# A change to a kernel

A Trainium2 kernel in raw Bass. Each change is traced through the code before it is run; then its result is given, and at the end why.

## The inputs

From the reference program:

~~~python
D_MODEL = 2048
BATCH = 1
SEQ = 256
DEPTH = 1
CTX_LEN = 256
GRID_W = 64
GLA_HEADS = 4
GLA_V_WIDTH = D_MODEL // 2
GLA_K_WIDTH = GLA_V_WIDTH // 2
GLA_HEAD_K = GLA_K_WIDTH // GLA_HEADS
GLA_HEAD_V = GLA_V_WIDTH // GLA_HEADS
GLA_GATE_RANK = 16
GLA_GATE_TEMP = 16.0
GLA_CHUNK = 64
HY_WIDTH = D_MODEL // 2
HY_EMB_DIM = 33
HY_FILTER_HIDDEN = 64
HY_N_INNER = 2
HY_FAST_DECAY = 0.3
HY_SLOW_DECAY = 1.5
HY_DECAY_TARGET = 1e-2
FFN_HIDDEN = ((8 * D_MODEL // 3 + 255) // 256) * 256
NORM_EPS = 1e-6
IN_SIZES = (GLA_K_WIDTH, GLA_K_WIDTH, GLA_V_WIDTH, GLA_GATE_RANK, GLA_GATE_RANK,
            GLA_V_WIDTH, 3 * HY_WIDTH, 2 * D_MODEL)
IN_WIDTH = sum(IN_SIZES)
IN_OFFSETS = tuple(sum(IN_SIZES[:i + 1]) for i in range(len(IN_SIZES) - 1))
CTX_COL_START = IN_SIZES[0]
CTX_COL_END = sum(IN_SIZES[:5])
kernel_name = "hybrid_gla_hyena_dit_layer"
~~~

The reference program's inputs, by name, type and shape:

~~~text
x: float32 [1, 256, 2048]
c: float32 [1, 2048]
ctx: float32 [1, 256, 2048]
c_ctx: float32 [2048]
w_ada: float32 [1, 2048, 12288]
b_ada: float32 [1, 12288]
norm_pre_mix: float32 [1, 2048]
norm_post_mix: float32 [1, 2048]
norm_pre_ffn: float32 [1, 2048]
norm_post_ffn: float32 [1, 2048]
w_in: float32 [1, 2048, 10272]
gla_wg_f: float32 [1, 16, 512]
gla_bg_f: float32 [1, 512]
gla_wg_b: float32 [1, 16, 512]
gla_bg_b: float32 [1, 512]
gla_norm: float32 [1, 256]
hy_short_w: float32 [1, 3, 3072]
hy_short_b: float32 [1, 3072]
hy_emb_w: float32 [1, 33, 64]
hy_emb_b: float32 [1, 64]
hy_mlp_w: float32 [1, 2, 64, 64]
hy_mlp_b: float32 [1, 2, 64]
hy_freq: float32 [1, 3, 64]
hy_out_w: float32 [1, 64, 2048]
hy_skip: float32 [1, 1024]
p_gla: float32 [1, 1024, 2048]
p_hy: float32 [1, 1024, 2048]
w_out: float32 [1, 2048, 2048]
ffn_gate: float32 [1, 2048, 5632]
ffn_up: float32 [1, 2048, 5632]
ffn_down: float32 [1, 5632, 2048]
~~~

## The kernel

This version passes the check below. Parts that the changes do not touch are left out, as marked.

~~~python
import math
from contextlib import ExitStack
import numpy as np
import concourse.bass as bass
from concourse import mybir
D, SEQ, CTX = 2048, 256, 256
HEADS, DK, DV, RANK = 4, 128, 256, 16
KW_, VW_ = HEADS * DK, HEADS * DV
CHUNK, TEMP = 64, 16.0
HY, EMB, HID = 1024, 33, 64
FFN = 5632
EPS = 1e-6
P = 128
KD = D // P
# ... lines 15 to 18 left out
K_ID, K_ONE, K_TRI, K_TRC, K_REL, K_FWD = 0, 128, 256, 640, 896, 1408
K_SEL = K_FWD + 512
K_END = K_SEL + 32
def layer(nc, x, c, ctxt, c_ctx, w_ada, b_ada, n_pre_mix, n_post_mix, n_pre_ffn, n_post_ffn, w_in,
# ... lines 23 to 27 left out
    MUL, ADD, SUB = ALU.mult, ALU.add, ALU.subtract
    es = ExitStack()
    with es:
        def sem(name):
            return es.enter_context(nc.semaphore(name))
        KB = 1024
        O_RAW, O_HI, O_A2, O_ACC, O_GB = 0, 32 * KB, 48 * KB, 56 * KB, 64 * KB
        O_HX, O_RC, O_M, O_C = 72 * KB, 104 * KB, 136 * KB, 192 * KB
# ... lines 36 to 40 left out
        es.enter_context(nc.sbuf_tensor("arena", [P, ARENA], u8))
        BASE = nc.sbuf_base - ARENA
        def at(name, off, shape, dt=f32):
            return nc.alloc_sbuf_tensor_at(name, shape, dt, offset=BASE + off)
# ... lines 45 to 49 left out
        hi_end = at("hi_end", O_M + 16 * KB, [P, 2, 1024], f32r)
        a2raw = at("a2raw", O_A2, [P, 2, 1024])
        acc = at("acc", O_ACC, [P, D])
        grow = at("grow", O_GB, [P, D])
        hxc = at("hxc", O_HX, [P, 2, KD, 512], f32r)
        hx, hc = hxc[:, 0], hxc[:, 1]
        ada_raw = [at(f"ada_raw{i}", O_M + o * KB, [P, 4, 512]) for i, o in enumerate((0, 8, 48))]
# ... lines 57 to 64 left out
        toks = at("toks", O_M + 16 * KB, [P, 4, D])
# ... lines 66 to 72 left out
        junk = at("junk", O_GB, [P, D])
        junkc = at("junkc", O_HX + 16 * KB, [P, D])
        acck2 = at("acck2", O_M + 52 * KB, [P, 1024])
# ... lines 76 to 82 left out
        kk2 = at("kk2", O_M, [P, 2, 2, HY])
        kl = at("kl", O_M + 16 * KB, [P, 2, KW_])
        vl = at("vl", O_M + 20 * KB, [P, 2, VW_])
        kc = at("kc", O_M + 28 * KB, [P, 2, KW_])
        lr = at("lr", O_M + 32 * KB, [P, 512])
        qt = at("qt", O_M + 36 * KB, [P, HEADS, SEQ])
        vc = at("vc", O_M + 40 * KB, [P, 2, VW_])
        g = at("g", O_M + 40 * KB, [P, 8, SEQ])
        lac = at("lac", O_M + 48 * KB, [P, 2, 1024])
        otok = at("otok", O_M + 48 * KB, [P, 2, HEADS, DV])
        ot = at("ot", O_M + 48 * KB, [P, 8, SEQ])
# ... lines 94 to 96 left out
        s0 = at("s0", O_RC + 8 * KB, [P, 8, DV])
        ks = at("ks", O_RC + 16 * KB, [P, 2, 2, KW_])
        kt = at("kt", O_RC + 24 * KB, [P, HEADS, SEQ])
        osq = at("osq", O_RC + 28 * KB, [P, 2, DV])
        lac_h = at("lac_h", O_RC + 16 * KB, [P, 2, 1024], f32r)
        lac_l = at("lac_l", O_M + 48 * KB, [P, 2, 1024], f32r)
        la_h = at("la_h", O_RC + 24 * KB, [P, 2, 1024], f32r)
        la_l = at("la_l", O_M + 8 * KB, [P, 2, 1024], f32r)
        tri_r = at("tri_r", O_GB, [P, 5, P], f32r)
        t_a = at("t_a", O_M, [P, 2, 1024])
        t_b = at("t_b", O_M + 8 * KB, [P, 2, 1024])
        ex = at("ex", O_M, [P, 2, 2, 2, P])
        qq = at("qq", O_M + 4 * KB, [P, 2, 2, 2, P])
        sn = at("sn", O_M + 8 * KB, [P, 2, 3, DV])
        sm = at("sm", O_M + 14 * KB, [P, 2, 2, P])
        em = at("em", O_GB, [P, 2, 2, P])
        kh = at("kh", O_GB + 2 * KB, [P, 2, 2, P])
        sx = at("sx", O_GB + 4 * KB, [P, 2, P])
        zc = at("zc", O_GB + 6 * KB, [P, 2, SEQ])
        u_ = at("u", O_M + 28 * KB, [P, 8, SEQ])
        x0 = at("x0", O_M + 20 * KB, [P, 8, SEQ])
        ut = at("ut", O_RC + 16 * KB, [P, 2, HY])
        yhy = at("yhy", O_M + 40 * KB, [P, 8, SEQ])
        inv = at("inv", O_M + 16 * KB, [P, 2, SEQ])
        tf = at("tf", O_GB, [P, 4, 512])
        ab = at("ab", O_RC + 24 * KB, [P, 2, 2, 512])
        kb = at("kb", O_RC + 12 * KB, [P, 2, 512])
        mg = at("mg", O_RC, [P, 32, SEQ])
        ohl = at("ohl", O_M, [P, 8, 512], f32r)
        yhl = at("yhl", O_M + 20 * KB, [P, 8, 512], f32r)
        mer = at("mer", O_HX, [P, KD, 512], f32r)
        evh = at("evh", O_M + 36 * KB, [P, 2, SEQ])
        pa = at("pa", O_M + 38 * KB, [P, 2, SEQ])
        pb = at("pb", O_M + 40 * KB, [P, 2, SEQ])
        evc = at("evc", O_EVC, [P, 2, SEQ])
        x1 = at("x1", O_RC, [P, 2, D])
        xn = at("xn", O_M, [P, 2, D])
        yt = at("yt", O_M + 16 * KB, [P, 2, D])
        evt2 = at("evt2", O_M + 36 * KB, [P, 4, SEQ])
# ... lines 136 to 141 stand in the diff
        hs = at("hs", O_RC + 16 * KB, [P, 4, 512], f32r)
        yo = at("yo", O_HX, [P, 2, D])
        junk2 = at("junk2", O_M, [P, 2, D])
        cp = at("cp", O_C, [P, K_END])
        col1 = at("col1", O_COL, [P, P])
        col2 = at("col2", O_COL + 512, [P, 112])
        modc = at("modc", O_COL + 960, [P, 6, KD])
        csp = at("csp", O_CS, [P, KD, 32])
        cs = csp[:].rearrange("p k a -> p a k")[:, 0:2, :]
        modb = at("modb", O_MB, [P, 3, 2, KD])
        st = at("st", O_COL + 1472, [P, 40])
        eps = at("eps", O_COL + 1632, [P, 1])
        ident = cp[:, K_ID:K_ID + P]
        ones = cp[:, K_ONE:K_ONE + P]
# ... lines 156 to 163 left out
        ps = es.enter_context(nc.psum_tensor("ps", [P, 4096], f32))
        def bank(b, n=1):
            return ps[:, 512 * b:512 * (b + n)]
# ... lines 167 to 191 left out
        a2_done, s_sum, s_shift = sem("a2_done"), sem("s_sum"), sem("s_shift")
        s_wgz, s_kks, s_kkl, s_inv = sem("s_wgz"), [sem(f"s_kks{i}") for i in range(2)], [sem(f"s_kkl{i}") for i in range(2)], sem("s_inv")
        s_row = [sem(f"s_row{i}") for i in range(4)]
        s_x1 = sem("s_x1")
        j_act, j_dve, j_pe = sem("j_act"), sem("j_dve"), sem("j_pe")
        j_cols, j_mod, j_x, w_half = sem("j_cols"), sem("j_mod"), sem("j_x"), sem("w_half")
        j_xn0 = sem("j_xn0")
        j_sum, j_xn, w_sq = sem("j_sum"), sem("j_xn"), sem("w_sq")
        n_pe, n_act, n_dve = sem("n_pe"), sem("n_act"), sem("n_dve")
        f_act, f_add, f_up = sem("f_act"), sem("f_add"), sem("f_up")
        g_silu, s_hi, s_lo = sem("g_silu"), sem("s_hi"), sem("s_lo")
        f_silu, f_dve, s_grow = sem("f_silu"), sem("f_dve"), sem("s_grow")
        hs_hi, hs_lo = sem("hs_hi"), sem("hs_lo")
        e_act, e_dve = sem("e_act"), sem("e_dve")
# ... lines 206 to 212 stand in the diff
                  + [("mg", i, 4) for i in range(16)] + [("p", i, 4) for i in range(8)]
                  + [("w", i, 16) for i in range(2)])
        UNITS = [(None, "kv", u % 3, u // 3, False) for u in range(NKV)]
        UNITS += [(n, kind, i, q, q == cnt - 1) for n, (kind, i, cnt) in enumerate(GROUPS)
                  for q in range(cnt)]
        NM = len(UNITS)
        NG = FFN // 256
        NF = 8 * NG
        LAG = 3
        N_GRP = {kind: [n for n, gr in enumerate(GROUPS) if gr[0] == kind] for kind, _, _ in GROUPS}
        def last_unit(n):
            return NKV + sum(cnt for _, _, cnt in GROUPS[:n + 1]) - 1
        def unit_done(eng, u):
# ... lines 226 to 236 left out
            kind, i, _ = GROUPS[n]
            if kind in ("p", "w"):
                return 4 * (i % 2)
            return 4 + 2 * (n % 2)
        STEPS = [("lrsum", 0, 25, "apd"), ("decay", 1, 27, "pa"), ("dexp", 1, 28, "a"),
                 ("dln", 1, 29, "ad"), ("dcut", 1, 30, "ad"), ("ctxw", 0, 33, "pad"), ("ctxs", 0, 36, "pa"),
                 ("decay", 0, 37, "pa"), ("dexp", 0, 38, "a"), ("dln", 0, 39, "ad"),
                 ("dcut", 0, 40, "ad"), ("kstate", 0, 43, "pad"), ("kturn", 0, 45, "pad")]
        for h in range(HEADS):
            STEPS += [("cum", h, 46 + 8 * h, "pad"), ("score", h, 49 + 8 * h, "pd"),
                      ("mix", h, 52 + 8 * h, "pa")]
        STEPS += [("osum", 0, 79, "ad"), ("oturn", 0, 83, "pd"), ("uturn", 0, 86, "pa")]
        for i in range(2):
# ... lines 250 to 258 stand in the diff
            return [n for n, s in enumerate(STEPS) if s[2] == u]
        def upto(table, engine, n):
            return sum(engine in s[-1] for s in table[:n + 1])
        def enter_step(eng, me, table, sems, n):
            order = table[n][-1]
            k = order.index(me)
            for e in (order[:k] if k else "pda"):
                v = upto(table, e, n if k else n - 1)
                if v and (k or e != me):
                    eng.wait_ge(sems[e], v)
        NW = 6
        IN_HI_W = [NM - 2, NM - 1, NM, NM + 1]
        def high_of(uu):
            return hi_w[:, IN_HI_W.index(uu), :] if uu in IN_HI_W else hi[:, uu % 4, :]
        RESULTS = [(0, 0, 1024), (0, 1024, D), (1, 0, 1024), (1, 1024, 1536), (1, 1536, D)]
# ... lines 274 to 283 left out
        def a2_part(a):
# ... lines 285 to 290 left out
            return chunk, half, r // 2, a2raw[:, a % 2, :], acc[:, 1024 * half:1024 * (half + 1)]
        def a2_at(u):
            return [NKS + a for a, v in enumerate(A2_AT) if v == u]
        START = [("turn", 0, "pda"), ("turn", 1, "pd")]
# ... lines 295 to 340 left out
        def _(sp):
            sp.dma_start(toks[:, 0:2, :], x.rearrange("(t p) n -> p t n", p=P)).then_inc(s_x, 16)
            ada = w_ada[:, 0:2 * D].rearrange("(k p) (c n) -> p k c n", p=P, c=2)
# ... lines 344 to 352 left out
            def weight_load(uu):
                if NKV + 5 <= uu < NKV + RING:
                    sp.wait_ge(a2_done, NKS)
# ... lines 356 to 423 left out
        def _(pool):
            for v, r0, nr in ((b_ada[:, 0:2 * D], 32, 32), (b_ada[:, 3 * D:5 * D], 64, 32),
# ... lines 426 to 429 left out
            def a2_load(a):
                if a >= 2:
                    pool.wait_ge(a2_done, a - 1)
                chunk, half, k, dst, _ = a2_part(a)
                c0 = D * chunk + 1024 * half
# ... lines 435 to 459 left out
            for e in "pda":
                pool.wait_ge(x_sem[e], upto(STEPS, e, stepno("mix", HEADS - 1)))
# ... lines 462 to 471 left out
            pool.wait_ge(x_sem["d"], upto(STEPS, "d", stepno("gsum", 1)))
            pool.dma_start(grow[:], b_ada[:, 2 * D:3 * D].broadcast_to([P, D])).then_inc(s_row[0], 16)
            for a in range(57, 60):
                a2_load(a)
            pool.wait_ge(x_sem["p"], upto(STEPS, "p", stepno("red")))
            pool.dma_start(acc[:], n_post_mix.broadcast_to([P, D])).then_inc(s_row[1], 16)
# ... lines 478 to 487 left out
            pool.dma_start(grow[:], b_ada[:, 5 * D:6 * D].broadcast_to([P, D])).then_inc(s_row[2], 16)
# ... lines 489 to 491 left out
            pool.dma_start(acc[:], n_post_ffn.broadcast_to([P, D])).then_inc(s_row[3], 16)
        @block.scalar
        def _(act):
            mine = [0]
            def link(ins):
                mine[0] += 1
                ins.then_inc(c_act, 1)
                act.wait_ge(c_act, mine[0])
# ... lines 500 to 518 left out
            def start_step(name, i=0):
# ... lines 520 to 525 left out
                else:
                    rows_ = slice(0, P if i else HID)
# ... lines 528 to 536 left out
            def rms(s_):
                nc.scalar.activation(st[:, 4 + 2 * s_:6 + 2 * s_], st[:, 2 * s_:2 * s_ + 2], ACT.Sqrt,
                                     bias=eps[:, 0:1], scale=1.0 / D).then_inc(s_rms, 1)
            def ready(func):
                nc.scalar.activation(st[:, 39:40], eps[:, 0:1], func)
            def kv_copy(idx):
                g_, s_, t = piece(0, idx)
                act.wait_ge(kv_pe, idx + 1)
                nc.scalar.activation(kvp[:, 11 - (4 * g_ + 2 * s_ + t), :], bank(idx % 4), ACT.Copy
                                     ).then_inc(kv_ev0, 1)
            def cut_high(uu):
# ... lines 548 to 552 left out
                nc.scalar.activation(high_of(uu), raw[:, slot_of(uu), :], ACT.Copy
                                     ).then_inc(hi_done, 1)
            def rows(b):
# ... lines 556 to 558 left out
                nc.scalar.activation(modrow[:], bank(6), ACT.Copy).then_inc(ada_rows, 1)
# ... lines 560 to 578 left out
            def spectrum(m):
                act.wait_ge(spec_pe, m + 1)
                i, k, half = m // 4, m // 2 % 2, m % 2
                nc.scalar.activation(kk[:, i, k, 512 * half:512 * (half + 1)], bank(7), ACT.Copy
# ... lines 583 to 591 left out
            rows(0)
# ... lines 593 to 615 left out
            rows(1)
# ... lines 617 to 623 left out
            for b in range(1, NB):
# ... lines 625 to 630 left out
                if b < NB - 1:
                    rows(b + 1)
# ... lines 633 to 643 left out
            def evac(n):
# ... lines 645 to 655 left out
                else:
                    if n:
                        act.wait_ge(ev_dve, n)
                    if kind == "p":
                        nc.scalar.activation(evh[:], halves(b + 2, 1), ACT.Copy)
                    nc.scalar.activation(evc[:], halves(b, 1), ACT.Copy).then_inc(ev_act, 1)
# ... lines 662 to 666 left out
            def step(n):
                name, i, _, order = STEPS[n]
                enter_step(act, "a", STEPS, x_sem, n)
                done = x_sem["a"]
                flat_a = t_a[:].rearrange("p a n -> p (a n)")
                if name == "lrsum":
                    act.wait_ge(kv_pe, 12 * (NB - 1) + LR_LAST + 2)
                    nc.scalar.activation(lrq[:], bank(7), ACT.Copy).then_inc(done, 1)
                elif name == "decay":
                    nc.scalar.activation(flat_a, bank(0, 4), ACT.Abs).then_inc(done, 1)
                elif name == "dexp":
                    act.wait_ge(done, upto(STEPS, "a", n - 1))
                    nc.scalar.activation(flat_a, flat_a, ACT.Exp, scale=-1.0).then_inc(done, 1)
                elif name == "dln":
                    act.wait_ge(done, upto(STEPS, "a", n - 1))
                    nc.scalar.activation(flat_a, flat_a, ACT.Ln, bias=1.0).then_inc(done, 1)
                elif name == "dcut":
                    if i:
                        act.wait_ge(s_tri, 16)
                        nc.scalar.activation(tri_r[:].rearrange("p a n -> p (a n)"),
# ... lines 687 to 692 stand in the diff
                    nc.scalar.activation(s0[:].rearrange("p a n -> p (a n)"), bank(0, 4), ACT.Copy
                                         ).then_inc(done, 1)
                elif name == "kturn":
                    nc.scalar.activation(kt[:].rearrange("p a n -> p (a n)"), bank(0, 2), ACT.Copy
                                         ).then_inc(done, 1)
                elif name == "cum":
                    r = bank(0, 2).rearrange("p (h a n) -> p a h n", h=2, n=CHUNK)
                    nc.scalar.activation(
                        ex[:].rearrange("p a b c (h n) -> p (a b c) h n", h=2), r, ACT.Exp)
                    nc.scalar.activation(em[:].rearrange("p a b (h n) -> p (a b) h n", h=2),
                                         r[:, 0:8:2], ACT.Exp, scale=-1.0).then_inc(done, 1)
                elif name == "mix":
                    nc.scalar.activation(otok[:, :, i, :], bank(0).rearrange("p (t n) -> p t n", t=2),
                                         ACT.Copy)
                    for t in range(2):
                        ins = nc.scalar.activation(osq[:, t, :], bank(0)[:, DV * t:DV * (t + 1)],
                                                   ACT.Square, accum_out=so[:, 0, t, i:i + 1])
                    ins.then_inc(done, 1)
                elif name == "osum":
                    act.wait_ge(done, upto(STEPS, "a", n - 1))
                    nc.scalar.activation(so[:, 1], so[:, 0], ACT.Sqrt, bias=eps[:, 0:1],
                                         scale=1.0 / DV).then_inc(done, 1)
                elif name == "dft":
                    nc.scalar.activation(ab[:, 1].rearrange("p a n -> p (a n)"), bank(2, 2), ACT.Copy
                                         ).then_inc(done, 1)
                elif name == "uturn":
                    nc.scalar.activation(ut[:].rearrange("p a n -> p (a n)"), bank(0, 4), ACT.Copy
                                         ).then_inc(done, 1)
            step(stepno("lrsum"))
            for uu in range(NKV + 3, NM):
# ... lines 723 to 733 left out
                for n in steps_at(done):
                    if "a" in STEPS[n][3] and n != stepno("lrsum"):
# ... lines 736 to 747 left out
            def root(dst, src, part):
                return nc.scalar.activation(st[:, dst:dst + 1], st[:, src:src + 1], ACT.Sqrt,
                                            bias=part, scale=1.0 / D)
# ... lines 751 to 760 left out
            link(x_square(0, 0, D, 22))
# ... lines 762 to 772 left out
            link(x_square(1, 1536, D, 39))
# ... lines 774 to 786 left out
            def high_at(base_u, j, slot, it=None, per=16):
# ... lines 788 to 792 left out
                nc.scalar.activation(hi[:, slot, :], raw[:, uu % RING, :], ACT.Copy
                                     ).then_inc(hi_done, 1)
            def gate_up(it, j):
                high_at(NM, j, j % 4, it)
                if j in (10, 18):
# ... lines 798 to 800 left out
                    nc.scalar.activation(ft[:, 0].rearrange("p (t n) -> p t n", t=2),
                                         halves(4 * k, 1), ACT.Copy)
                    nc.scalar.activation(ft[:, 1].rearrange("p (t n) -> p t n", t=2),
                                         halves(4 * k + 2, 1), ACT.Copy).then_inc(f_act, 1)
# ... lines 805 to 811 left out
            def hidden_high(kt_i, slot, it=None):
# ... lines 813 to 819 left out
                nc.scalar.activation(hs[:, slot, 0:256], src, ACT.Copy).then_inc(hs_hi, 1)
            for j in range(4, 20):
                gate_up(NG // 2 - 1, j)
                if j == 4:
                    act.wait_ge(a2_done, 128)
                    nc.scalar.activation(acc_h[:], acc[:], ACT.Copy).then_inc(s_hi, 1)
# ... lines 826 to 836 left out
            for kt_i in range(KF - 4, KF):
                hidden_high(kt_i, kt_i % 4)
                for half in range(2):
# ... lines 840 to 845 left out
                    nc.scalar.activation(end_high(kt_i, half), raw[:, uu % RING, :], ACT.Copy
# ... lines 847 to 857 left out
            nc.scalar.activation(st[:, 34:35], st[:, 32:33], ACT.Sqrt, bias=eps[:, 0:1], scale=1.0 / D
# ... lines 859 to 867 left out
            nc.scalar.activation(st[:, 35:36], st[:, 36:37], ACT.Sqrt, bias=st[:, 33:34], scale=1.0 / D
                                 ).then_inc(e_act, 1)
        @block.vector
        def _(dve):
            mine = [0]
            V = nc.vector
            def link(ins):
                mine[0] += 1
                ins.then_inc(c_dve, 1)
                dve.wait_ge(c_dve, mine[0])
# ... lines 878 to 913 left out
            def filter_pair(m):
                i, cols = m // 2, slice(512 * (m % 2), 512 * (m % 2 + 1))
# ... lines 916 to 918 left out
                V.tensor_tensor(filt_f[:], bank(7), win[:, i, cols], MUL)
                link(V.tensor_tensor(filt_b[:], bank(5), win[:, i, cols], MUL))
                if i == 0:
                    link(V.memset(filt_b[0:1, :], 0.0))
                V.tensor_tensor(filt_e[:, i, cols], filt_f[:], filt_b[:], ADD)
                V.tensor_tensor(filt_o[:, i, cols], filt_f[:], filt_b[:], SUB).then_inc(flt_dve, 1)
            def a2(a):
# ... lines 926 to 931 left out
                elif a in (60, 64, 65):
                    dve.wait_ge(x_sem["d"], upto(STEPS, "d", stepno("row")))
                elif a in (96, 97):
                    dve.wait_ge(j_cols, 1)
                if k == 0 or a == 60:
                    V.tensor_scalar(dst, src, cs[:, 0, k:k + 1], None, MUL).then_inc(a2_done, 1)
                else:
                    dve.wait_ge(a2_done, a if chunk == 3 else a - 1)
                    V.scalar_tensor_tensor(dst, src, cs[:, 0, k:k + 1], dst, MUL, ADD
                                           ).then_inc(a2_done, 1)
            def normalize(s_, cols):
                for t in (2 * s_, 2 * s_ + 1):
                    ins = V.tensor_scalar(toks[:, t, cols], toks[:, t, cols], st[:, 8 + t:9 + t],
# ... lines 945 to 952 left out
            def columns(b):
# ... lines 954 to 957 left out
                kt_ = slice(2 * b, 2 * b + 2)
# ... lines 959 to 962 left out
            def first_features(k, s_):
# ... lines 964 to 968 left out
                V.tensor_tensor(low, src, high.bitcast(f32), SUB).then_inc(hx_done, 1)
            def features(b, s_):
                for q in range(2):
# ... lines 972 to 976 left out
                    V.tensor_tensor(low, src, high.bitcast(f32), SUB).then_inc(hx_done, 1)
            def kv_evac(b, idx):
# ... lines 979 to 987 left out
                if b == NB - 1:
                    dst = (kl, kc)[s_][:, t, :] if g_ == 0 else \
                        (vl, vc)[s_][:, t, 512 * (g_ - 1):512 * g_]
                V.tensor_tensor(dst, bank(idx % 4), part, ADD).then_inc(kv_ev, 1)
            def cut_low(uu):
                V.tensor_tensor(lo[:, slot_of(uu), :], raw[:, slot_of(uu), :],
                                high_of(uu).bitcast(f32), SUB).then_inc(lo_done, 1)
# ... lines 995 to 1001 left out
            normalize(0, slice(0, 256))
# ... lines 1003 to 1008 left out
            normalize(0, slice(256, D))
# ... lines 1010 to 1012 left out
            normalize(1, slice(0, 256))
            first_features(0, 1)
            first_features(1, 1)
            normalize(1, slice(256, D))
# ... lines 1017 to 1039 left out
            def evac(n):
# ... lines 1041 to 1047 left out
                elif kind in ("g", "mg"):
                    if kind == "g":
                        dve.wait_ge(x_sem["p"], upto(STEPS, "p", stepno("ctxs")))
                    dst = (g if kind == "g" else mg)[:, 2 * i:2 * i + 2]
                    V.tensor_tensor(dst, halves(b, 0), evc[:], ADD).then_inc(ev_dve, 1)
                elif kind == "zh":
# ... lines 1054 to 1061 left out
                    rows = lambda a, t: a[:, t].rearrange("p (r w) -> p r w", w=64)
                    link(ins)
                    for k, a, z in ((0, slice(1, 64), slice(0, 63)), (2, slice(0, 63), slice(1, 64))):
                        for t in range(2):
                            d = rows(dst, t)[:, :, a]
                            ins = V.scalar_tensor_tensor(d, rows(evc, t)[:, :, z], taps(k, 2 * i + t),
# ... lines 1068 to 1074 left out
                elif kind == "p":
# ... lines 1076 to 1082 left out
                    V.tensor_tensor(mer[:, 2 * i:2 * i + 2, 256:512], pa[:],
                                    mer[:, 2 * i:2 * i + 2, 0:256].bitcast(f32), SUB
# ... lines 1085 to 1087 left out
                                grow[:, 1024 * i:1024 * (i + 1)], MUL).then_inc(j_dve, 1)
            def first_gated():
                dve.wait_ge(mm_done, last_unit(N_GRP["w"][0]) + 1)
                dve.wait_ge(x_sem["d"], upto(STEPS, "d", stepno("row")))
                gated(0, 0)
                dve.wait_ge(w_sq, 1)
                gated(0, 1)
            def step(n):
                name, i, _, order = STEPS[n]
                enter_step(dve, "d", STEPS, x_sem, n)
                done = x_sem["d"]
                if name == "lrsum":
                    link(V.memset(lr[:], 1.0))
                    for j in range(4):
# ... lines 1102 to 1107 stand in the diff
                elif name == "row":
                    dve.wait_ge(s_row[1], 16)
                    V.tensor_tensor(grow[:], grow[:], acc[:], MUL).then_inc(done, 1)
                elif name == "dln":
                    dst = lac if i else la
                    V.scalar_tensor_tensor(dst[:].rearrange("p a n -> p (a n)"), bank(0, 4), 0.0,
                                           t_a[:].rearrange("p a n -> p (a n)"), ALU.min, SUB
                                           ).then_inc(done, 1)
                elif name == "dcut":
                    dst, src, high = (lac_l, lac, lac_h) if i else (la_l, la, la_h)
                    V.tensor_tensor(dst[:], src[:], high[:].bitcast(f32), SUB).then_inc(done, 1)
                elif name == "ctxw":
                    for d in range(2):
                        ins = V.tensor_tensor(t_b[:, d, :], t_a[:, d, :],
                                              kc[:].rearrange("p a n -> p (a n)"), MUL)
                    ins.then_inc(done, 1)
                elif name == "kstate":
                    for d in range(2):
                        ins = V.tensor_tensor(ks[:, d].rearrange("p a n -> p (a n)"), t_a[:, d, :],
# ... lines 1127 to 1130 left out
                elif name == "cum":
                    qh = qt[:, i, :].rearrange("p (t n) -> p t n", t=2)
                    kh_ = kt[:, i, :].rearrange("p (t n) -> p t n", t=2)
                    for d in range(2):
                        for m in range(2):
                            V.tensor_tensor(qq[:, d, :, m, :], ex[:, d, :, m, :], qh, MUL)
                        ins = V.tensor_tensor(kh[:, d], em[:, d], kh_, MUL)
                    ins.then_inc(done, 1)
                elif name == "score":
                    for k in range(3):
                        for d in range(2):
                            ch = 3 - k if d else k
                            prev = sn[:, d, k - 1, :] if k else s0[:, 4 * d + i, :]
                            at_ = 64 * (ch % 2) + (0 if d else 63)
                            r = PLACE[d, k]
                            ins = V.scalar_tensor_tensor(sn[:, d, k, :], prev,
                                                         ex[:, d, ch // 2, 1, at_:at_ + 1],
                                                         ps[:, 256 * r:256 * (r + 1)], MUL, ADD)
                        if k < 2:
                            link(ins)
                    for d in range(2):
                        for t in range(2):
                            c0 = 1536 + 256 * d + P * t
                            ins = V.copy_predicated(sm[:, d, t, :], keep[d], ps[:, c0:c0 + P])
                    link(ins)
                    V.tensor_tensor(sx[:], sm[:, 0], sm[:, 1], ADD).then_inc(done, 1)
                elif name == "osum":
                    link(V.reciprocal(so[:, 1], so[:, 1]))
                    for t in range(2):
                        for h in range(HEADS):
                            ins = V.tensor_scalar(otok[:, t, h, :], otok[:, t, h, :],
                                                  so[:, 1, t, h:h + 1], None, MUL)
                    ins.then_inc(done, 1)
                elif name == "oturn":
                    dve.wait_ge(g_silu, 2)
                    o4 = ot[:].rearrange("p (h e) n -> p h e n", e=2)
                    g4 = g[:].rearrange("p (h e) n -> p h e n", e=2)
                    p4 = bank(0, 4).rearrange("p (h e n) -> p h e n", e=2, n=SEQ)
                    for e in range(2):
                        ins = V.scalar_tensor_tensor(o4[:, :, e, :], p4[:, :, e, :],
# ... lines 1171 to 1173 left out
                elif name == "dft":
# ... lines 1175 to 1177 left out
                    for ri in range(2):
                        ins = V.tensor_tensor(ab[:, 1, ri], bank(ri), ab[:, 1, ri], SUB)
                    ins.then_inc(done, 1)
                elif name == "ksum":
                    dve.wait_ge(s_kkl[i], 16)
                    dve.wait_ge(done, upto(STEPS, "d", n - 1))
                    half = slice(512 * i, 512 * (i + 1))
                    for ri in range(2):
                        ins = V.tensor_tensor(kb[:, ri], kk2[:, 0, ri, half], kk2[:, 1, ri, half], SUB)
# ... lines 1187 to 1191 left out
                elif name in ("prod_a", "prod_b"):
                    dve.wait_ge(done, upto(STEPS, "d", n - 1))
                    n_, half = int(name == "prod_b"), slice(512 * i, 512 * (i + 1))
# ... lines 1195 to 1199 left out
                    V.tensor_tensor(kr, tf[:, 0], tf[:, 1], SUB)
                    V.tensor_tensor(ki, tf[:, 2], tf[:, 3], ADD).then_inc(done, 1)
                elif name == "gsum":
                    dve.wait_ge(done, upto(STEPS, "d", n - 1))
                    half = slice(512 * i, 512 * (i + 1))
                    for ri in range(2):
                        ins = V.tensor_tensor(kk2[:, 1, ri, half], kk2[:, 0, ri, half], kb[:, ri], SUB)
# ... lines 1207 to 1210 left out
                elif name == "idft":
                    dve.wait_ge(ev_dve, N_GRP["zh"][-1] + 1)
                    pairs = lambda a: a.rearrange("p (n e) -> p n e", e=2)
                    for k in range(4):
                        ch = 4 * i + k
                        ins = V.scalar_tensor_tensor(pairs(yhy[:, ch, :]), pairs(u_[:, ch, :]),
                                                     col2[:, SKIP + ch:SKIP + ch + 1],
                                                     ps[:, 256 * k:256 * (k + 1)].rearrange(
# ... lines 1219 to 1222 left out
                elif name == "cut":
                    src, dst = ((ot, ohl), (yhy, yhl))[i]
                    link(V.tensor_copy(dst[:, :, 0:256], src[:]))
                    V.tensor_tensor(dst[:, :, 256:512], src[:], dst[:, :, 0:256].bitcast(f32), SUB
                                    ).then_inc(done, 1)
            for uu in range(NKV + 3, NM):
# ... lines 1229 to 1240 left out
                for n in steps_at(done):
                    if "d" in STEPS[n][3]:
# ... lines 1243 to 1249 left out
            def add_part(dst, src, part):
                return V.tensor_scalar(st[:, dst:dst + 1], st[:, src:src + 1], 1.0 / D, part, MUL, ADD)
            def scaled(t, half):
                cols = slice(1024 * half, 1024 * (half + 1))
                return V.tensor_scalar(xn[:, t, cols], x1[:, t, cols], st[:, 26 + t:27 + t], None, MUL)
            def scaled_part(part):
                cols = slice(512 * part, 512 * (part + 1))
                return V.tensor_scalar(xn[:, 1, cols], x1[:, 1, cols], st[:, 27:28], None, MUL)
            dve.wait_ge(ev_act, N_GRP["w"][0] + 1)
            V.tensor_scalar(st[:, 16:18], st[:, 12:14], 1.0 / D, EPS, MUL, ADD).then_inc(j_sum, 1)
# ... lines 1260 to 1267 left out
            gain(0, 1024, D).then_inc(j_x, 1)
# ... lines 1269 to 1284 left out
            gain(1, 1536, D).then_inc(j_x, 1)
# ... lines 1286 to 1300 left out
            for m in range(KD // 2):
                dve.wait_ge(n_act, 2 * m + 2)
                pair, e = slice(2 * m, 2 * m + 2), evt2[:, 2 * (m % 2):2 * (m % 2) + 2, :]
                link(V.tensor_copy(hx2[:, pair, 0:256], e))
                V.tensor_tensor(hx2[:, pair, 256:512], e, hx2[:, pair, 0:256].bitcast(f32), SUB
# ... lines 1306 to 1308 left out
            def low_at(uu, it=None, per=16):
                dve.wait_ge(hi_done, (uu + 1) if it is None else it * per + (uu + 1))
                V.tensor_tensor(lo[:, uu % RING, :], raw[:, uu % RING, :],
                                hi[:, uu % 4, :].bitcast(f32), SUB).then_inc(lo_done, 1)
# ... lines 1313 to 1340 left out
            def hidden_low(kt_i, slot, it=None):
# ... lines 1342 to 1344 left out
                V.tensor_tensor(hs[:, slot, 256:512], src, hs[:, slot, 0:256].bitcast(f32), SUB
                                ).then_inc(hs_lo, 1)
            for j in range(4, 20):
                gate_up(NG // 2 - 1, j)
                if j == 6:
                    dve.wait_ge(s_hi, 1)
                    V.tensor_copy(ones_r[:], ones)
                    V.tensor_tensor(acc_l[:], acc[:], acc_h[:].bitcast(f32), SUB).then_inc(s_lo, 1)
# ... lines 1353 to 1367 left out
            for kt_i in range(KF - 4, KF):
                hidden_low(kt_i, kt_i % 4)
                for half in range(2):
                    uu = NM + NF + 2 * kt_i + half
                    dve.wait_ge(hi_done, uu + 1)
                    V.tensor_tensor(lo[:, uu % RING, :], raw[:, uu % RING, :],
                                    end_high(kt_i, half).bitcast(f32), SUB).then_inc(lo_done, 1)
            def scaled_row(b, width):
                t, cols = b // 4, slice(512 * (b % 4), 512 * (b % 4) + 512 * width)
                V.tensor_tensor(yo[:, t, cols], bank(b, width), grow[:, cols], MUL
# ... lines 1378 to 1384 left out
            link(V.tensor_tensor(grow[:], grow[:], acc[:], MUL))
# ... lines 1386 to 1401 left out
            V.tensor_scalar(st[:, 33:34], st[:, 33:34], 1.0 / D, EPS, MUL, ADD).then_inc(y_sum, 1)
# ... lines 1403 to 1411 left out
        def _(pe):
            mm, turn = nc.tensor.matmul, nc.tensor.transpose
            def start_step(name, i=0):
# ... lines 1415 to 1424 left out
                elif name == "sine":
                    pe.wait_ge(s_emb, 64)
                    if i == 0:
                        ins = mm(bank(7)[0:HID, 0:256], embw[:], ztile[:], start=True, stop=True)
                    else:
                        ins = mm(bank(7)[:, 0:256], mlpw[:, i - 1].rearrange("p a n -> p (a n)"),
                                 hdn[0:HID, i - 1, :], start=True, stop=True)
                    ins.then_inc(done, 1)
            def filter_pair(m):
# ... lines 1434 to 1442 left out
                for half, b in ((0, 7), (1, 5)):
                    rows_ = slice(HID * half, HID * (half + 1))
                    ins = mm(bank(b), hdn[rows_, 0, i:SEQ:2], outw[rows_, c0:c0 + 512],
                             start=True, stop=True)
                ins.then_inc(flt_pe, 1)
            def spectrum(m):
# ... lines 1449 to 1455 left out
                ins = mm(bank(7), fwd[:, i, k, :], src[:, i, 512 * half:512 * (half + 1)], start=True,
                         stop=True)
                ins.then_inc(spec_pe, 1)
            def ada_unit(n):
# ... lines 1460 to 1464 left out
                for q in range(4):
                    ins = mm(bank(6)[32 * q:32 * q + 32, :], csp[:, 4 * (n % 4) + q, :],
# ... lines 1467 to 1469 left out
            def shift_sums(pieces):
                pe.wait_ge(a2_done, pieces)
                for j in range(8):
                    ins = mm(bank(6)[:, 16 + j:17 + j], acck[:, P * j:P * (j + 1)], ones[:, 0:1],
# ... lines 1474 to 1480 left out
            def keep_running(n):
                for _ in range(n):
                    mm(bank(1)[:, 0:P], ident, ident, start=True, stop=True)
# ... lines 1484 to 1497 left out
            def rank_products(m):
# ... lines 1499 to 1502 left out
                for q in range(4):
                    k = 4 * m + q
                    ins = mm(bank(7)[32 * q:32 * q + 32, :].rearrange("p (t n) -> p t n", t=4),
# ... lines 1506 to 1508 left out
            def high_products(b, uu, kq, feat, k, first, w_h=None):
                for t in range(2):
                    c0 = 256 * kq + P * t
                    mm(bank(b + t), (hi[:, uu % 4, :] if w_h is None else w_h)[:, c0:c0 + P],
                       feat[:, k, :], start=first, stop=False)
            def low_products(b, uu, kq, feat, k, last):
                for t in range(2):
                    c0 = 256 * kq + P * t
                    ins = mm(bank(b + t)[:, 0:256], lo[:, uu % RING, c0:c0 + P], feat[:, k, 0:256],
                             start=False, stop=last)
                return ins
            def token_products(b, feat, t, k, uu, c0, first, last):
                h_, l_ = feat[:, k, P * t:P * (t + 1)], feat[:, k, 256 + P * t:256 + P * (t + 1)]
                w_h, w_l = high_of(uu)[:, c0:c0 + 512], lo[:, slot_of(uu), c0:c0 + 512]
                mm(bank(b), h_, w_h, start=first, stop=False)
                mm(bank(b), h_, w_l, start=False, stop=False)
                return mm(bank(b), l_, w_h, start=False, stop=last)
# ... lines 1526 to 1537 left out
            def unit(uu):
                n, kind, i, q, _ = UNITS[uu]
                b = banks_of(n)
                if q == 0:
# ... lines 1542 to 1544 left out
                    if kind == "p" and i == 0:
                        for e in "pda":
                            if e != "p":
                                pe.wait_ge(x_sem[e], upto(STEPS, e, stepno("red")))
# ... lines 1549 to 1562 left out
                        pe.wait_ge(ev_dve, N_GRP["p"][q // 2] + 1)
                    for t in range(2):
                        for s in range(2):
                            ins = token_products(b + 2 * t + s, mer, t, q, uu, 512 * s, q == 0,
                                                 q == KD - 1)
                ins.then_inc(mm_done, 1)
            def step(n):
                name, i, _, order = STEPS[n]
                enter_step(pe, "p", STEPS, x_sem, n)
                done = x_sem["p"]
                if name == "lrsum":
                    pe.wait_ge(kv_ev, 12 * (NB - 1))
                    for j in range(4):
                        ins = mm(bank(0)[32 * j:32 * j + RANK, :],
# ... lines 1577 to 1585 stand in the diff
                    for j in range(4):
                        rows, t = slice(32 * j, 32 * j + RANK + 1), j // 2
                        ins = mm(bank(j), lr[rows, 256 * i + P * t:256 * i + P * (t + 1)],
                                 wgz[rows, :], start=True, stop=True, tile_position=(32 * j, 0))
                elif name == "ctxw":
                    pe.wait_ge(s_tri, 16)
                    for d in range(2):
                        for t in range(2):
                            far = 1 - t if (t == 0) == (d == 0) else None
                            cols = slice(512 * d, 512 * (d + 1))
                            mm(bank(2 * d + t), tri_r[:, d], lac_h[:, t, cols], start=True,
                               stop=False)
                            ins = mm(bank(2 * d + t), tri_r[:, d], lac_l[:, t, cols], start=False,
                                     stop=far is None)
                            if far is not None:
                                mm(bank(2 * d + t), tri_r[:, 2], lac_h[:, far, cols], start=False,
                                   stop=False)
                                ins = mm(bank(2 * d + t), tri_r[:, 2], lac_l[:, far, cols],
                                         start=False, stop=True)
                elif name == "ctxs":
                    for d in range(2):
                        for h in range(HEADS):
                            r = 4 * d + h
                            for t in range(2):
                                ins = mm(ps[:, 256 * r:256 * (r + 1)],
                                         t_b[:, d, 512 * t + P * h:512 * t + P * (h + 1)],
                                         vc[:, t, DV * h:DV * (h + 1)], start=(t == 0),
                                         stop=(t == 1))
                elif name == "kstate":
                    for d in range(2):
                        for t in range(2):
                            mm(bank(2 * d + t), tri_r[:, 3 + d], la_h[:, t, 512 * d:512 * (d + 1)],
                               start=True, stop=False)
                            ins = mm(bank(2 * d + t), tri_r[:, 3 + d],
                                     la_l[:, t, 512 * d:512 * (d + 1)], start=False, stop=True)
                elif name == "kturn":
                    for h in range(HEADS):
                        for t in range(2):
                            ins = turn(ps[:, 256 * h + P * t:256 * h + P * (t + 1)],
                                       kl[:, t, P * h:P * (h + 1)], ident)
                elif name == "cum":
                    for d in range(2):
                        for t in range(2):
                            for half in range(2):
                                rows = slice(64 * half, 64 * half + 64)
                                part = rel[d].rearrange("p (v n) -> p v n", v=2)[rows, :, rows]
                                dst = bank(half)[:, P * (2 * d + t):P * (2 * d + t + 1)]
                                ins = mm(dst.rearrange("p (v n) -> p v n", v=2),
                                         la[rows, t, 512 * d + P * i:512 * d + P * (i + 1)], part,
                                         start=True, stop=True)
                elif name == "score":
                    for (d, k), r in PLACE.items():
# ... lines 1638 to 1654 stand in the diff
                           vl[:, t, DV * i:DV * (i + 1)], start=(t == 0), stop=False)
                    for d in range(2):
                        for ch in range(4):
                            k, c0 = 3 - ch if d else ch, 64 * (ch % 2)
                            s_ = sn[:, d, k - 1, :] if k else s0[:, 4 * d + i, :]
                            ins = mm(bank(0)[c0:c0 + 64, DV * (ch // 2):DV * (ch // 2 + 1)],
                                     qq[:, d, ch // 2, 1, c0:c0 + 64], s_, start=False,
                                     stop=(d == 1 and ch >= 2),
                                     tile_position=(0, c0))
                elif name == "oturn":
                    for t in range(2):
                        for j in range(8):
                            ins = turn(ps[:, SEQ * j + P * t:SEQ * j + P * (t + 1)],
                                       otok[:, t, j // 2, P * (j % 2):P * (j % 2 + 1)], ident)
                elif name == "uturn":
                    pe.wait_ge(ev_dve, N_GRP["zh"][7] + 1)
                    for t in range(2):
                        for j in range(8):
                            ins = turn(ps[:, 1024 * t + P * j:1024 * t + P * (j + 1)],
                                       u_[:, j, t:SEQ:2], ident)
                elif name == "dft":
                    for e in range(2):
                        for ri in range(2):
                            ins = mm(bank(2 * e + ri), fwd[:, e, ri, :],
                                     ut[:, e, 512 * i:512 * (i + 1)], start=True, stop=True)
                elif name == "idft":
                    pe.wait_ge(s_inv, 16)
                    for k in range(4):
                        ch = 4 * i + k
                        for e in range(2):
                            for ri in range(2):
                                ins = mm(ps[:, 256 * k + P * e:256 * k + P * (e + 1)],
# ... lines 1687 to 1690 left out
            def column_sums():
                for j in range(KD):
                    ins = mm(bank(0)[:, j:j + 1], acc[:, P * j:P * (j + 1)], ones[:, 0:1],
                             start=True, stop=True)
                for j in range(8):
                    ins = mm(bank(0)[:, KD + j:KD + j + 1], acck2[:, P * j:P * (j + 1)],
                             ones[:, 0:1], start=True, stop=True)
# ... lines 1698 to 1742 left out
            for uu in range(NKV, NM - NW):
# ... lines 1744 to 1749 left out
                for n in steps_at(uu):
                    if "p" in STEPS[n][3]:
# ... lines 1752 to 1766 left out
            pe.wait_ge(a2_done, 96)
# ... lines 1768 to 1809 left out
            for j in range(16):
                ffn_unit(j, NG // 2 - 2)
                if j == 11:
                    pe.wait_ge(s_lo, 1)
                    pe.wait_ge(f_up, NG - 1)
                    for q in range(4):
                        cols = slice(512 * q, 512 * (q + 1))
                        mm(bank(q), ones_r[:], acc_h[:, cols], start=True, stop=False)
                        ins = mm(bank(q), ones_r[:], acc_l[:, cols], start=False, stop=True)
# ... lines 1819 to 1848 left out
            def last_products(t, half, quarters=range(2)):
                for s in quarters:
                    b, cols = 4 * t + 2 * half + s, slice(512 * s, 512 * s + 512)
                    for kt_i in range(KF - 3, KF):
# ... lines 1853 to 1857 left out
                        w_h = end_high(kt_i, half)[:, cols]
                        w_l = lo[:, (NM + NF + 2 * kt_i + half) % RING, cols]
                        mm(bank(b), h_, w_h, start=False, stop=False)
                        mm(bank(b), h_, w_l, start=False, stop=False)
                        ins = mm(bank(b), l_, w_h, start=False, stop=kt_i == KF - 1)
# ... lines 1863 to 1869 left out
def constants():
    f = np.float32
    j, i = np.meshgrid(np.arange(P), np.arange(P), indexing="ij")
    same = j // CHUNK == i // CHUNK
# ... lines 1874 to 1897 left out
    tt = np.concatenate([step, np.ones(1, f)])[:, None]
# ... lines 1899 to 1914 left out
def kernel(**inputs):
# ... lines 1916 to 1936 left out
    args.append(nc.dram_tensor("out_0", (SEQ, D), _mybir.dt.float32, kind="ExternalOutput").ap())
    layer(nc, *args)
    r = _run(nc, [arrays], core_ids=[0])
    return r.results[0]["out_0"].reshape(1, SEQ, D)
~~~

## The check

Each version is built for the chip and then run in the instruction-level simulator with its race detector on. The run must end, and the outputs must be finite and agree with the reference within bounds. A version can fail by a data race, a semaphore race, a deadlock, NaN or inf, wrong values, a read of memory that it has not written, or a refusal by the build. The simulator fills memory that was never written with NaN and refuses most reads of bytes that still belong to an earlier tile.

## Change 1, to the kernel above

~~~diff
--- before.py
+++ after.py
@@ -136,6 +136,8 @@
         hx2 = at("hx2", O_HX, [P, KD, 512], f32r)
         acc_h = at("acc_h", O_RC + 24 * KB, [P, D], f32r)
         acc_l = at("acc_l", O_ACC, [P, D], f32r)
+        acc_g = at("acc_g", O_M, [P, D], f32r)
+        ones_g = at("ones_g", O_M + 8 * KB, [P, P], f32r)
         ones_r = at("ones_r", O_M + 52 * KB, [P, P], f32r)
         hf = at("hf", O_M, [P, FFN // P, SEQ])
         ft = at("ft", O_M + 44 * KB, [P, 4, 512])
@@ -206,7 +208,7 @@
         y_done, y_inv = sem("y_done"), sem("y_inv")
         y_sq, y_row, y_sum = sem("y_sq"), sem("y_row"), sem("y_sum")
         s_out = sem("s_out")
-        c_act, c_dve, c_pe = sem("c_act"), sem("c_dve"), sem("c_pe")
+        c_act, c_dve = sem("c_act"), sem("c_dve")
         NKV = 24
         GROUPS = ([("q", i, 4) for i in range(2)] + [("g", i, 4) for i in range(4)]
                   + [("zh", i, 4) for i in (4, 5, 6, 7, 8, 9, 10, 11, 0, 1, 2, 3)]
@@ -250,9 +252,9 @@
             STEPS += [("ksum", i, 88 + 14 * i, "d"), ("dft", i, 91 + 14 * i, "pad"),
                       ("prod_a", i, 94 + 14 * i, "d"), ("prod_b", i, 97 + 14 * i, "d"),
                       ("gsum", i, 100 + 14 * i, "d")]
-        STEPS += [("idft", 0, 117, "pd"), ("idft", 1, 121, "pd"), ("red", 0, 127, "pd"),
+        STEPS += [("idft", 0, 117, "pd"), ("idft", 1, 121, "pd"), ("rcut", 0, 124, "ad"), ("red", 0, 127, "pd"),
                   ("cut", 0, 130, "d"), ("row", 0, 133, "d"), ("cut", 1, 139, "d")]
-        PLACE = {(0, 0): 0, (1, 0): 2, (1, 1): 1, (0, 1): 3, (0, 2): 4, (1, 2): 5}
+        PLACE = {(0, 0): 0, (1, 0): 2, (1, 1): 4, (0, 1): 1, (0, 2): 3, (1, 2): 5}
         def stepno(name, i=0):
             return next(n for n, s in enumerate(STEPS) if s[:2] == (name, i))
         def steps_at(u):
@@ -687,6 +689,10 @@
                                              cp[:, K_TRI:K_TRI + 5 * P], ACT.Copy)
                     dst, src = (lac_h, lac) if i else (la_h, la)
                     nc.scalar.activation(dst[:], src[:], ACT.Copy).then_inc(done, 1)
+                elif name == "rcut":
+                    act.wait_ge(a2_done, 60)
+                    nc.scalar.activation(ones_g[:], ones, ACT.Copy)
+                    nc.scalar.activation(acc_g[:], acc[:], ACT.Copy).then_inc(done, 1)
                 elif name in ("ctxw", "kstate"):
                     nc.scalar.activation(flat_a, bank(0, 4), ACT.Exp).then_inc(done, 1)
                 elif name == "ctxs":
@@ -1102,6 +1108,9 @@
                         ins = V.tensor_copy(lr[32 * j:32 * j + RANK, :],
                                             bank(0)[32 * j:32 * j + RANK, :])
                     ins.then_inc(done, 1)
+                elif name == "rcut":
+                    dve.wait_ge(a2_done, 60)
+                    V.tensor_tensor(acc_l[:], acc[:], acc_g[:].bitcast(f32), SUB).then_inc(done, 1)
                 elif name == "red":
                     dve.wait_ge(s_row[0], 16)
                     V.tensor_tensor(grow[:], bank(0, 4), grow[:], ADD).then_inc(done, 1)
@@ -1577,9 +1586,10 @@
                                  sel[:, RANK * (j % 2):RANK * (j % 2 + 1)], lrq[:], start=True,
                                  stop=True, tile_position=(0, 32 * j))
                 elif name == "red":
-                    pe.wait_ge(a2_done, 60)
                     for q in range(4):
-                        ins = mm(bank(q), ones, acc[:, 512 * q:512 * (q + 1)], start=True, stop=True)
+                        cols = slice(512 * q, 512 * (q + 1))
+                        mm(bank(q), ones_g[:], acc_g[:, cols], start=True, stop=False)
+                        ins = mm(bank(q), ones_g[:], acc_l[:, cols], start=False, stop=True)
                 elif name == "decay":
                     if i:
                         pe.wait_ge(s_wgz, 128)
@@ -1638,17 +1648,13 @@
                         ch = 3 - k if d else k
                         half, t = ch % 2, ch // 2
                         rows = slice(64 * half, 64 * half + 64)
-                        if r == 5:
-                            for d_ in range(2):
-                                for t_ in range(2):
-                                    c0 = 1536 + 256 * d_ + P * t_
-                                    mm(ps[:, c0:c0 + P], kh[:, d_, t_, :], qq[:, d_, t_, 0, :],
-                                       start=True, stop=True)
-                            pe.wait_ge(c_pe, i + 1)
-                        ins = mm(ps[:, 256 * r:256 * (r + 1)], ks[rows, d, t, P * i:P * (i + 1)],
-                                 vl[rows, t, DV * i:DV * (i + 1)], start=True, stop=True)
-                        if r == 4:
-                            ins.then_inc(c_pe, 1)
+                        mm(ps[:, 256 * r:256 * (r + 1)], ks[rows, d, t, P * i:P * (i + 1)],
+                           vl[rows, t, DV * i:DV * (i + 1)], start=True, stop=True)
+                    for d in range(2):
+                        for t in range(2):
+                            c0 = 1536 + 256 * d + P * t
+                            ins = mm(ps[:, c0:c0 + P], kh[:, d, t, :], qq[:, d, t, 0, :],
+                                     start=True, stop=True)
                 elif name == "mix":
                     for t in range(2):
                         mm(bank(0)[:, DV * t:DV * (t + 1)], sx[:, t, :],
~~~

### Trace

1. Diff in order.
- Hunk 1 adds `acc_g` at `O_M` (2048 × 4 = 8 KiB) and `ones_g` at `O_M + 8 KB` (512 bytes), both f32r.
- Hunk 2 drops semaphore `c_pe`.
- Hunk 3 adds step `("rcut", 0, 124, "ad")` before `red` and rewrites `PLACE`.
- Hunk 4 is ACT's `rcut`: copies `ones` and `acc` to `ones_g` and `acc_g`.
- Hunk 5 is DVE's `rcut`: writes `acc_l`, over `acc`'s bytes.
- Hunk 6 makes `red` two f32r matmuls per bank 0-3 and drops its `a2_done` wait.
- Hunk 7 rewrites PE's `score`: six row-half products, then four full-row products in bank 3, with no `c_pe` wait.

2. Does `rcut` overwrite live bytes at `O_M`? `kk2` spans `O_M` to +16 KiB and carries the filter products into the inverse transform. ACT leads order "ad", so `enter_step` has k = 0 and waits for p and d up to step n-1. That includes both `idft` steps on PE and DVE, so `kk2`'s consumers in the step table have finished. `inv` starts at +16 KiB, clear of `ones_g`'s end at +8.5 KiB.

3. Can a later writer reach `acc_g` too soon? `ohl` at `O_M` is written by `cut` 0, order "d". Its entry waits for p up to `row`, which includes `red`'s PE increment. PE has read `acc_g` and `ones_g` by then.

4. Does the split itself order? ACT waits `a2_done` at 60 before reading `acc`. DVE is second in "ad", so it waits for x_sem["a"] including `rcut`, then subtracts in place: `V.tensor_tensor(acc_l[:], acc[:], acc_g[:].bitcast(f32), SUB)`. ACT's read of `acc` is complete by then, and input and output match element for element. ACT's increment sits on its second activation; its queue is strict FIFO, and `dcut` i=1 pairs `tri_r` with its copy likewise. `red` on PE has k = 0 and waits for a and d up to `rcut`. The dropped `a2_done` wait is implied by those two.

5. Is `red` legal and right? Each bank gets an f32r product with `start=True, stop=False`, then `start=False, stop=True`, both 512 columns, one bank. The ones are exact, and high plus low restores `acc`. Pool's `acc` load waits for x_sem["p"] at `red`, so it cannot overwrite `acc_l` early.

6. Could the earlier wait at unit 124 deadlock? DVE now waits for a count that DVE itself raises. If piece 59 came after `rcut` in DVE's program, that would hang. `A2_AT` and the loop order are left out, so this stays unresolved. Pool loads 57-59 after `gsum` 1 (unit 114), which leaves about ten units.

7. PLACE, old table, by hand; bank = r // 2, half = ch % 2:
- (0,0) r0 bank 0 half 0; (1,0) ch 3 r2 bank 1 half 1.
- (1,1) ch 2 r1 bank 0 half 0; (0,1) ch 1 r3 bank 1 half 1.
- (0,2) ch 2 r4 bank 2 half 0; (1,2) ch 1 r5 bank 2 half 1.
Banks 0 and 1 each saw one row half. Only bank 2 saw both, and there `pe.wait_ge(c_pe, i + 1)` held r5 until r4's increment.

8. New table, in dictionary order:
- (0,0) r0 bank 0 half 0
- (1,0) r2 bank 1 half 1
- (1,1) r4 bank 2 half 0
- (0,1) r1 bank 0 half 1
- (0,2) r3 bank 1 half 0
- (1,2) r5 bank 2 half 1
Each of banks 0, 1 and 2 now takes one write from rows 0-63 and one from rows 64-127. All cover the same 128 output partitions, hence the same quadrants.

9. What orders r1 after r0? `rows = slice(64 * half, 64 * half + 64)` makes them different row tiles. The PSUM page of the Trainium skill says different row tiles may not access one bank at the same time, that software must synchronise them, and that two such writes to one bank × quadrant raise the collision error. `enter_step` acts only at the step's entry; inside the loop no wait remains. The only wait removed from `score` was exactly this one, and its single pair has become three.

10. Does distance close it? Between r0 and r1 stand r2 and r4. r4 uses r0's rows, so it must follow r0 there, and r1 is issued after r4. The TensorE page of the Trainium skill says matmuls start and complete in program order. That makes live overlap of r0 and r1 small in practice, and each of the other two pairs is likewise three places apart. But in-order start and completion does not forbid overlap: that page has one matmul's drain overlap the next one's fill, and its packed row tiles run concurrently. The old code had four full-row matmuls between r4 and r5 and still waited on the semaphore. Spacing is therefore a timing argument rather than an ordering edge.

11. Do other places keep the rule? `cum` gives each half its own `bank(half)`, and `decay` gives each row tile its own `bank(j)`. The pairs in `score` are the only printed ones that mix row tiles in a bank unguarded. The full-row products write bank 3 alone, untouched by r0 to r5 (columns below 1536).

12. Are values affected otherwise? DVE indexes the same `PLACE`, so each state reads its own region. Each product is a single `start=True` matmul; clearing bits leaves the neighbour's data. The last `ins` is now the final bank-3 product; matmuls complete in program order, so an increment on it covers all ten. Where that increment is attached is left out.

13. Weighing: the `rcut` and `red` half orders cleanly apart from the unseen `A2_AT`. The fault met first is in `score` for head 0, at unit 49: r1 writes bank 0 from rows 64-127 after r0 wrote it from rows 0-63 with no semaphore between, then likewise banks 1 and 2. The forecast is a PSUM bank conflict between row tiles. The doubt is whether the detector accepts the in-order spacing of three matmuls as ordering.

Verdict before the run: it fails with a data race (chance of passing: 36 in 100).

### Result

The version failed with a data race.

~~~text
PsumBankConflict: PSUM bank conflict (core 0): PE WRITE(ps) and the earlier PE WRITE(ps) both use PSUM bank 0, partitions 0-31, and nothing orders them: the earlier instruction is PE instruction #1358 and engine PE is only synchronized with PE instructions through #1309. PSUM collision: two Tensor Engine matmuls from different row tiles (stationary operands at SBUF partitions 0 and 64, tiling mode 64x128) write the same PSUM bank quadrant (partitions 0-127 and 0-127) without ordering. The PE array runs different row tiles of one tiling mode concurrently; on trn2 this is NRT error 1004 (PSUM_COLLISION) at 4 or more fp32 columns per matmul and silently wrong sums at 1-2 columns.
Prior Instruction I-7100 :  PE Matmult wait:S[step_a]>=14 out=[dt.float32@ps_set:[[4096, 128], [1, 256]]] in=[dt.float32@vl_89_set:[[2048, 64], [1, 256]], dt.float32@ks_102_set:[[2048, 64], [1, 128]]] start_tensor_calc=True stop_tensor_calc=True tile_size=(64, 128) tile_position=(0, 0) 
Current Instruction I-7103 :  PE Matmult out=[dt.float32@ps_set+256:[[4096, 128], [1, 256]]] in=[dt.float32@vl_89_set+131072:[[2048, 64], [1, 256]], dt.float32@ks_102_set+131072:[[2048, 64], [1, 128]]] start_tensor_calc=True stop_tensor_calc=True tile_size=(64, 128) tile_position=(64, 0) 
~~~

## Trying a fix

Steps 8 and 9 of the trace found this fault. I-7100 is r0, rows 0-63, `ps_set`; I-7103 is r1, rows 64-127, `ps_set+256`, both bank 0. PE is synchronized only through #1309, short of #1358. One completion wait before r1 must cover r0, r2 and r4.

~~~diff
--- before.py
+++ after.py
@@ -209,5 +209,5 @@
         y_sq, y_row, y_sum = sem("y_sq"), sem("y_row"), sem("y_sum")
         s_out = sem("s_out")
-        c_act, c_dve = sem("c_act"), sem("c_dve")
+        c_act, c_dve, c_pe = sem("c_act"), sem("c_dve"), sem("c_pe")
         NKV = 24
         GROUPS = ([("q", i, 4) for i in range(2)] + [("g", i, 4) for i in range(4)]
@@ -1649,6 +1649,10 @@
                         half, t = ch % 2, ch // 2
                         rows = slice(64 * half, 64 * half + 64)
-                        mm(ps[:, 256 * r:256 * (r + 1)], ks[rows, d, t, P * i:P * (i + 1)],
-                           vl[rows, t, DV * i:DV * (i + 1)], start=True, stop=True)
+                        if r == 1:
+                            pe.wait_ge(c_pe, i + 1)
+                        ins = mm(ps[:, 256 * r:256 * (r + 1)], ks[rows, d, t, P * i:P * (i + 1)],
+                                 vl[rows, t, DV * i:DV * (i + 1)], start=True, stop=True)
+                        if r == 4:
+                            ins.then_inc(c_pe, 1)
                     for d in range(2):
                         for t in range(2):
~~~

The new order is r0, r2, r4, wait, r1, r3, r5. In-order completion makes r4's increment cover all three first writers, so each bank's second row tile is ordered. Each head raises `c_pe` once, matching `i + 1`, and the semaphore existed in the passing kernel. The last `ins` stays the final bank-3 product. The main risk is `rcut` at unit 124, because `A2_AT` is left out and piece 59 may come too late, which would deadlock. Chance of passing: 77 in 100.

The patched version passed the check.

The pass confirms that waiting on r4's completion orders both row tiles in banks 0, 1 and 2; the patched version was not run on a chip. It cures the fault and keeps `PLACE` and the `rcut` split, but gives up the removal of `c_pe` and any overlap of r1 with r0, r2 and r4, though r1 shares its bank only with r0. The printed lines show no other unguarded pair.

## Why change 1 failed

The PSUM page of the Trainium skill gives the deciding rule: different row tiles must not write one bank at the same time, and software must order them. Before the change, banks 0 and 1 each held one row half, and `pe.wait_ge(c_pe, i + 1)` guarded the only mixed bank. The chip is exposed to the collision error at this width; whether three-matmul spacing actually collides there was not run.

The trace in hindsight. The forecast was right, and by the real cause. Step 9 decided it, after the tables of steps 7 and 8; step 10 rightly refused to take spacing as ordering.

Step 3 is wrong in "waits for p up to `row`": `cut` 0 (unit 130) stands before `row` (133), so its entry waits for p up to `red`. The conclusion holds, as that count includes `red`'s PE increment.

Step 6 rested on the left-out `A2_AT`. The patched version keeps `rcut` at 124 and runs to the end, so that deadlock doubt closes. The doubt in step 13 is settled too: the checker does not take in-order issue as ordering between these two row tiles.

To carry over. When half-row matmuls are re-placed in PSUM or a wait between them is removed, tabulate bank, output quadrants and row half for every product; writes from two row tiles of one tiling mode to one bank and a common 32-partition quadrant need a wait on the first one's completion or an explicit drain between them, and program order on TensorE does not supply it.
